# A change to a kernel

A Trainium2 kernel in raw Bass for eight cores. Each change is traced through the code before it is run; then its result is given, and at the end why.

## The inputs

From the reference program:

~~~python
D_MODEL = 1024
BATCH = 4
SEQ = 8192
DEPTH = 2
CHUNK = 64
EXPAND = 2
E_A = EXPAND * D_MODEL // 2
E_B = EXPAND * D_MODEL // 2
A_GROUPS = 8
A_BLOCK = 128
B_GROUPS = 8
CONV_WIDTH = 31
PLE_DIM = 256
NORM_EPS = 1e-6
LN_EPS = 1e-5
N_IN = 3 * E_A + 3 * E_B + 2 * D_MODEL
SPLIT_IDX = [E_A, 2 * E_A, 3 * E_A, 3 * E_A + E_B, 3 * E_A + 2 * E_B,
             3 * E_A + 3 * E_B, 3 * E_A + 3 * E_B + D_MODEL]
def setup_inputs(seed: int = 0) -> dict:
    key = jax.random.key(seed)
    ks = jax.random.split(key, 20)
    f32 = jnp.float32
    nrm = lambda k, shape, scale: jax.random.normal(k, shape, f32) * scale
    return {
        "x": nrm(ks[0], (BATCH, SEQ, D_MODEL), 1.0),
        "p": nrm(ks[1], (DEPTH, BATCH, SEQ, PLE_DIM), 1.0),
        "norm_g": 1.0 + nrm(ks[2], (DEPTH, D_MODEL), 0.05),
        "w_in": nrm(ks[3], (DEPTH, D_MODEL, N_IN), D_MODEL ** -0.5),
        "b_in": nrm(ks[4], (DEPTH, N_IN), 0.02),
        "a_ln_g": 1.0 + nrm(ks[5], (DEPTH, E_A), 0.05),
        "a_ln_b": nrm(ks[6], (DEPTH, E_A), 0.02),
        "a_ws": nrm(ks[7], (DEPTH, A_GROUPS, A_BLOCK, A_BLOCK), A_BLOCK ** -0.5),
        "a_bs": 1.0 + nrm(ks[8], (DEPTH, A_GROUPS, A_BLOCK), 0.1),
        "b_conv_w": nrm(ks[9], (DEPTH, CONV_WIDTH, E_B), CONV_WIDTH ** -0.5),
        "b_conv_b": nrm(ks[10], (DEPTH, E_B), 0.02),
        "b_gn_g": 1.0 + nrm(ks[11], (DEPTH, E_B), 0.05),
        "b_gn_b": nrm(ks[12], (DEPTH, E_B), 0.02),
        "w_pa": nrm(ks[13], (DEPTH, E_A, D_MODEL), E_A ** -0.5),
        "w_pb": nrm(ks[14], (DEPTH, E_B, D_MODEL), E_B ** -0.5),
        "w_out": nrm(ks[15], (DEPTH, D_MODEL, D_MODEL), D_MODEL ** -0.5),
        "ple_norm_g": 1.0 + nrm(ks[16], (DEPTH, D_MODEL), 0.05),
        "w_ple_gate": nrm(ks[17], (DEPTH, D_MODEL, D_MODEL), D_MODEL ** -0.5),
        "w_ple": nrm(ks[18], (DEPTH, PLE_DIM, D_MODEL), PLE_DIM ** -0.5),
        "final_g": 1.0 + nrm(ks[19], (D_MODEL,), 0.05),
    }
~~~

## The kernel

This version passes the check below. Parts that the changes do not touch are left out, as marked.

~~~python
import numpy as np
from contextlib import ExitStack
import concourse.bass as bass
import concourse.mybir as mybir
from concourse.bass_utils import run_bass_kernel_spmd
F32 = mybir.dt.float32
BF16 = mybir.dt.bfloat16
AF = mybir.ActivationFunctionType
ALU = mybir.AluOpType
NCORES = 8
D = 1024
T = 512
PRE = 128
HW = 32
CW = 31
NS = 4
NCONV = 16
LAYER_BLOCKS = ['u0', 'u1', 'za0', 'za1', 'v0', 'v1', 'gt0', 'ab0', 'gt1', 'ab1', 'zb0', 'zb1',
                'ga0', 'pa0', 'ga1', 'pa1', 'gb0', 'gb1', 'pb0', 'pb1', 'out0', 'out1',
                'ple', 'pg0', 'pg1']
NBL = len(LAYER_BLOCKS)
CONV_BLOCKS = ['cw0', 'cw1']
BIDX = {n: i for i, n in enumerate(LAYER_BLOCKS)}
NSB = NBL + 2
NL = 2
WIN_OFF = dict(u=0, v=1024, za=2048, ab=3072, gt=4096, zb=5120, ga=6144, gb=7168)
BCH = {k: v // 128 for k, v in WIN_OFF.items()}
C_BIN = 0
C_NG = 128
C_LNG = 144
C_LNB = 160
C_CB = 176
C_GNG = 192
C_GNB = 208
C_PLEG = 224
C_FG = 240
C_CW = 248
C_FLAG = 760
NCOL = 768
class Ring:
    def __init__(self, n):
        self.uses = [0] * n
        self.among(range(n))
    def among(self, slots):
        self.slots, self.i = list(slots), 0
    def take(self):
        s = self.slots[self.i % len(self.slots)]
        self.i += 1
        self.uses[s] += 1
        return s, self.uses[s] - 1
class Norm:
    def __init__(self, idx, bk, src, nt, gcol, dst):
        self.idx, self.bk, self.src, self.nt, self.gcol, self.dst = idx, bk, src, nt, gcol, dst
class Halo:
    def __init__(self, l, n):
        self.l, self.n = l, n
        self.bk = {}
        self.w = {}
class Pass:
    def __init__(self, f, l, nt, tile, last):
        self.f, self.l, self.nt, self.tile, self.last = f, l, nt, tile, last
        self.xb = f % 2
        self.nb = nt // 128
        self.xl, self.pl = 16 * (f // 2 + f % 2), 16 * (f // 2 + 1)
        self.bk = {}
# ... lines 66 to 70 left out
class Plan:
    def __init__(self, ntile):
        self.banks = Ring(8)
# ... lines 74 to 102 left out
    def norm(self, src, nt, gcol, dst):
        n = Norm(self.norms, self.banks.take(), src, nt, gcol, dst)
        self.norms += 1
        return n
    def norm1(self, p):
        p.n1 = self.norm(('x', p.xb), p.nt, C_NG + p.l * 8, ('Bh', p.xb))
    def final(self, p):
        p.nf = self.norm(('x', p.xb), p.nt, C_FG, ('x', p.xb))
    def group(self, p, name, c, *wkey):
        p.bk[name, c] = self.banks.take()
        if wkey:
            self.used(p.w[wkey], p.bk[name, c])
    def used(self, w, bk):
        w['last'] = bk
    def load(self, p, *key):
        s, use = self.slots.take()
        first = p.l == 0 and key[0] != 'cw' and key not in self.seen
        if first:
            self.seen.add(key)
            self.casts[s] += 1
        else:
            self.loads[s] += 1
        p.w[key] = dict(key=key, p=p, slot=s, use=use, first=first, at=16 * (self.casts if first else self.loads)[s],
                        last=None)
        self.wseq.append(p.w[key])
    def half(self, p, name, hh):
        self.load(p, name, hh)
        for m in range(4):
            self.group(p, name, hh * 4 + m, name, hh)
    def glu_half(self, p, hh):
        for name in ('gt', 'ab'):
            self.half(p, name, hh)
            if p.own_halo:
                for m in range(4):
                    p.own_halo.bk[name, hh * 4 + m] = self.banks.take()
                    self.used(p.w[name, hh], p.own_halo.bk[name, hh * 4 + m])
    def tail(self, p):
        self.half(p, 'pg', 0)
        self.load(p, 'ple')
        for c in range(4):
            self.group(p, 'ple', c, 'ple')
        self.half(p, 'pg', 1)
        for c in range(4, 8):
            self.group(p, 'ple', c, 'ple')
    def layer(self, p):
        q = p.prev
        p.vb0 = self.vblocks
        self.vblocks += p.nb
        self.half(p, 'u', 0)
        if q:
            self.n2(q)
        self.half(p, 'u', 1)
        self.half(p, 'za', 0)
        if q:
            self.tail(q)
        else:
            self.setup = [self.banks.take() for i in range(4)]
        self.half(p, 'za', 1)
        for hh in range(2):
            self.load(p, 'v', hh)
            for b in range(p.nb):
                self.group(p, 'v', (hh, b), 'v', hh)
            if hh == 0 and q and q.l == 1:
                self.final(q)
            if hh == 0 and q and q.tile is None:
                self.halo_of_1 = Halo(1, self.norm(('x', q.xb, q.nt - HW), HW, C_NG + 8, 'Bhh'))
                p.halo_norm = p.next.halo = self.halo_of_1
        for hh in range(2):
            self.glu_half(p, hh)
        for g in range(8):
            self.group(p, 'mix', g)
        for hh in range(2):
            self.half(p, 'zb', hh)
        if p.halo and not p.own_halo:
            for hh in range(2):
                self.half(p.halo, 'gt', hh)
                self.half(p.halo, 'ab', hh)
        for hh in range(2):
            self.load(p, 'cw', hh)
            self.banks.among(range(4))
            for c in range(4 * hh, 4 * hh + 4):
                self.group(p, 'cv', c, 'cw', hh)
            self.banks.among(range(4, 8))
            for name in (('ga', 0), ('pa', 0), 'var', ('ga', 1)) if hh == 0 else (('pa', 1), ('gb', 0), 'var', ('gb', 1)):
                if name == 'var':
                    for c in range(4 * hh, 4 * hh + 4):
                        self.group(p, 'var', c)
                    if hh == 0 and p.next:
                        self.norm1(p.next)
                else:
                    self.half(p, *name)
        self.banks.among(range(8))
        for name in ('pb', 'out'):
            for hh in range(2):
                self.half(p, name, hh)
        if not p.next:
            self.n2(p)
    def n2(self, p):
        p.n2 = self.norm(('x', p.xb), p.nt, C_PLEG + p.l * 8, ('Bh', p.xb))
def build_program(ntile):
    nc = bass.Bass("TRN2", target_bir_lowering=False)
    TOK = T * ntile
    NTOKIN = PRE + TOK
    plan = Plan(ntile)
    passes = plan.passes
    xT_d = nc.dram_tensor("xT", [128, 8, NTOKIN], F32, kind="ExternalInput").ap()
    pT_d = nc.dram_tensor("pT", [NL, 128, 2, NTOKIN], F32, kind="ExternalInput").ap()
    wts_d = nc.dram_tensor("wts", [NL * NBL, 128, 4096], F32, kind="ExternalInput").ap()
    consts_d = nc.dram_tensor("consts", [128, NCOL], F32, kind="ExternalInput").ap()
    wsT_d = nc.dram_tensor("wsT", [128, 2 * 8 * 128], F32, kind="ExternalInput").ap()
    bsrep_d = nc.dram_tensor("bsrep", [128, 2 * 8 * 128], F32, kind="ExternalInput").ap()
    bvrow_d = nc.dram_tensor("bvrow", [1, 2 * 1024], F32, kind="ExternalInput").ap()
    mask_d = nc.dram_tensor("mask", [128, 32], F32, kind="ExternalInput").ap()
    wscr_d = nc.dram_tensor("wscr", [NL * NSB, 128, 4096], BF16).ap()
    x1_d = nc.dram_tensor("x1", [128, 8, TOK], F32).ap()
    ws1_d = nc.dram_tensor("ws1", [128, 1024], BF16).ap()
    bv1_d = nc.dram_tensor("bv1", [128, 1024], BF16).ap()
    ct1_d = nc.dram_tensor("ct1", [128, 1024], F32).ap()
    out_d = nc.dram_tensor("outT", [128, 8, TOK], F32, kind="ExternalOutput").ap()
    es = ExitStack()
    def sb(name, shape, dt):
        return es.enter_context(nc.sbuf_tensor(name, shape, dt))
    def sem(name):
        return es.enter_context(nc.semaphore(name))
    xT = [sb("xT0", [128, 8, T], F32), sb("xT1", [128, 8, T], F32)]
    Bh = [sb("Bh0", [128, 8, T], BF16), sb("Bh1", [128, 8, T], BF16)]
    Bu = sb("Bu", [128, 8, T], BF16)
    Bv = sb("Bv", [128, 8, T], BF16)
# ... lines 231 to 241 left out
    Bhh = sb("Bhh", [128, 8, HW], BF16)
# ... lines 243 to 249 left out
    Eb = sb("Eb", [128, 128], BF16)
    mask = sb("mask_sb", [128, 32], F32)
    ones_bf = sb("ones_bf", [128, 128], BF16)
    j128_bf = sb("j128_bf", [128, 128], BF16)
    nj128_bf = sb("nj128_bf", [128, 128], BF16)
    eps = sb("eps", [128, 2], F32)
    bst = sb("bst", [128, 4, 2, 6], F32)
    bmv = sb("bmv", [128, 4, 2], F32)
    bsd = sb("bsd", [128, 4, 2], F32)
    banks = [es.enter_context(nc.psum_tensor("ps%d" % i, [128, 512], F32)) for i in range(8)]
    filled = [sem("filled%d" % i) for i in range(8)]
    done = [sem("done%d" % i) for i in range(8)]
    wload = [sem("wload%d" % s) for s in range(NS)]
# ... lines 263 to 271 left out
    setup_dve = sem("setup_dve")
# ... lines 273 to 276 left out
    normed = sem("normed")
    za_done = sem("za_done")
    vstat = sem("vstat")
    bstat = sem("bstat")
    vsqrt = sem("vsqrt")
    vscale = sem("vscale")
# ... lines 283 to 298 left out
    def ccol(base, l, k):
        c = base + l * 8 + k
        return consts[:, c:c + 1]
    def bcol(l, ch):
        c = C_BIN + l * 64 + ch
        return consts[:, c:c + 1]
# ... lines 305 to 311 left out
    hsh_flat = hsh[:].rearrange("p a b t -> p (a b t)")
    cw_stage = [hsh_flat[:, 0:4096], hsh_flat[:, 4096:8192]]
    gv = F16[:].rearrange("p (b h) t -> p b (h t)", h=2)
    vhat = Bv[:].rearrange("p (b h) t -> p b (h t)", h=2)
    SETUP_DMA = 16 * 6
    HALF_COPIES = 16 * 16
    SETUP_SMALL, SETUP_ALL = 5, 21
    def norm_in(n, kc):
        if n.src[0] == 'xh':
            return xh[:, kc, :]
        t0 = n.src[2] if len(n.src) > 2 else 0
        return xT[n.src[1]][:, kc, t0:t0 + n.nt]
    def norm_out(n, kc):
        if n.dst == 'Bhh':
            return Bhh[:, kc, :]
        return (Bh if n.dst[0] == 'Bh' else xT)[n.dst[1]][:, kc, :n.nt]
    def widx(w):
        key, li = w['key'], w['p'].l
        if key[0] == 'cw':
            return li * NSB + NBL + key[1]
        return li * NSB + BIDX[key[0] + ''.join(str(k) for k in key[1:])]
# ... lines 333 to 344 left out
    def wview(s, nk=8):
        if nk == 8:
            return wring[:, s, :].rearrange("p (k n) -> p k n", k=8)
        return wring[:, s, 0:2048].rearrange("p (k n) -> p k n", k=2)
    def loaded(h, w):
        h.wait_ge((wcast if w['first'] else wload)[w['slot']], w['at'])
    def tensor_program(h):
        def group(bk, wv, m, rhs, nt, nk=8):
            b, k = bk
            if k:
                h.wait_ge(done[b], k)
            for kc in range(nk):
                ins = h.matmul(banks[b][:, :nt], lhsT=wv[:, kc, m * 128:(m + 1) * 128], rhs=rhs[:, kc, :nt],
                               start=(kc == 0), stop=(kc == nk - 1))
            ins.then_inc(filled[b])
        def halfblock(p, name, hh, rhs, nt):
            w = p.w[name, hh]
            loaded(h, w)
            for m in range(4):
                group(p.bk[name, hh * 4 + m], wview(w['slot']), m, rhs, nt)
# ... lines 365 to 380 left out
        def norm(n):
            b, k = n.bk
            if k:
                h.wait_ge(done[b], k)
            for kc in range(8):
                h.wait_ge(squares, 8 * n.idx + kc + 1)
                ins = h.matmul(banks[b][:, :n.nt], lhsT=ones_bf[:], rhs=By[:, kc, :n.nt],
                               start=(kc == 0), stop=(kc == 7))
            ins.then_inc(filled[b])
        def setup():
            h.wait_ge(setup_dve, SETUP_ALL)
            for i, (b, k) in enumerate(plan.setup):
                l, hh = divmod(i, 2)
                if k:
                    h.wait_ge(done[b], k)
                h.matmul(banks[b][:, :], lhsT=ones_bf[:], rhs=(ws1 if l else wsTbf)[:, hh * 512:(hh + 1) * 512],
                         start=True, stop=True).then_inc(filled[b])
        def glu_half(p, hh):
            for name in ('gt', 'ab'):
                halfblock(p, name, hh, Bh[p.xb], p.nt)
                if p.own_halo:
                    if name == 'gt' and hh == 0:
                        h.wait_ge(normed, 8 * p.own_halo.n.idx + 8)
                    for m in range(4):
                        group(p.own_halo.bk[name, hh * 4 + m], wview(p.w[name, hh]['slot']), m, Bhh, HW)
        def values(p, hh):
            w = p.w['v', hh]
            loaded(h, w)
            wv = wview(w['slot'])
            for blk in range(p.nb):
                b, k = p.bk['v', (hh, blk)]
                if k:
                    h.wait_ge(done[b], k)
                for kc in range(8):
                    h.matmul(banks[b][:, :], lhsT=Bh[p.xb][:, kc, blk * 128:(blk + 1) * 128], rhs=wv[:, kc, :],
                             start=(kc == 0), stop=False)
                h.matmul(banks[b][:, :], lhsT=Eb[:], rhs=bv2[:, hh * 512:hh * 512 + 512],
                         start=False, stop=True).then_inc(filled[b])
        def mix(p):
            h.wait_ge(vhat_done, p.vb0 + p.nb)
            for g in range(8):
                b, k = p.bk['mix', g]
                if k:
                    h.wait_ge(done[b], k)
                for blk in range(p.nb):
                    ins = h.matmul(banks[b][:, blk * 128:(blk + 1) * 128], lhsT=vhat[:, blk, g * 128:(g + 1) * 128],
                                   rhs=wsTbf[:, g * 128:(g + 1) * 128], start=True, stop=True)
                ins.then_inc(filled[b])
# ... lines 429 to 444 left out
        def centre_half(p, hh):
            for c in range(4 * hh, 4 * hh + 4):
                b, k = p.bk['cv', c]
                h.wait_ge(cev, 8 * p.f + c + 1)
                h.matmul(banks[b][:, :p.nt], lhsT=nj128_bf[:], rhs=br[:, c % 4, :p.nt], start=False, stop=True,
                         skip_group_check=True).then_inc(centred)
        def variance_half(p, hh):
            for c in range(4 * hh, 4 * hh + 4):
                b, k = p.bk['var', c]
                if k:
                    h.wait_ge(done[b], k)
                h.wait_ge(csq, 8 * p.f + c + 1)
                h.matmul(banks[b][:, :p.nt], lhsT=j128_bf[:], rhs=br[:, 4 + c % 4, :p.nt],
                         start=True, stop=True).then_inc(filled[b])
        def tail(p):
            halfblock_by_k(p, 'pg', Bh[p.xb], normed, 8 * p.n2.idx)
            w = p.w['ple',]
            loaded(h, w)
            h.wait_ge(pload[p.xb], p.pl)
            for c in range(4):
                group(p.bk['ple', c], wview(w['slot'], 2), c, pbf[:, p.xb], p.nt, 2)
            halfblock(p, 'pg', 1, Bh[p.xb], p.nt)
            for c in range(4, 8):
                group(p.bk['ple', c], wview(w['slot'], 2), c, pbf[:, p.xb], p.nt, 2)
        def layer(p):
            q, hb = p.prev, Bh[p.xb]
            h.wait_ge(normed, 8 * p.n1.idx + 8)
            halfblock(p, 'u', 0, hb, p.nt)
            if q:
                norm(q.n2)
            halfblock(p, 'u', 1, hb, p.nt)
            halfblock(p, 'za', 0, hb, p.nt)
            if q:
                tail(q)
            else:
                setup()
            halfblock(p, 'za', 1, hb, p.nt)
            if q and q.l < p.l:
                h.wait_ge(swapped, 16 * 3)
            values(p, 0)
            if q and q.nf:
                norm(q.nf)
            if p.halo_norm:
                norm(p.halo_norm.n)
            values(p, 1)
            glu_half(p, 0)
            glu_half(p, 1)
            mix(p)
            for hh in range(2):
                halfblock(p, 'zb', hh, hb, p.nt)
            if p.halo and not p.own_halo:
                h.wait_ge(normed, 8 * p.halo.n.idx + 8)
                for hh in range(2):
                    halfblock(p.halo, 'gt', hh, Bhh, HW)
                    halfblock(p.halo, 'ab', hh, Bhh, HW)
            conv_half(p, 0)
            halfblock(p, 'ga', 0, hb, p.nt)
            centre_half(p, 0)
            h.wait_ge(mix_done, 8 * p.f + 8)
            halfblock(p, 'pa', 0, Bu, p.nt)
            variance_half(p, 0)
            if p.next:
                norm(p.next.n1)
            halfblock(p, 'ga', 1, hb, p.nt)
            conv_half(p, 1)
            halfblock(p, 'pa', 1, Bu, p.nt)
            centre_half(p, 1)
            halfblock(p, 'gb', 0, hb, p.nt)
            variance_half(p, 1)
            halfblock(p, 'gb', 1, hb, p.nt)
            halfblock_by_k(p, 'pb', By, cy, 8 * p.f)
            halfblock(p, 'pb', 1, By, p.nt)
            halfblock_by_k(p, 'out', Bu, merged, 8 * p.f)
            halfblock(p, 'out', 1, Bu, p.nt)
        h.wait_ge(setup_dve, SETUP_SMALL)
        norm(passes[0].n1)
        norm(passes[0].halo.n)
        for p in passes:
            layer(p)
        norm(p.n2)
        tail(p)
        norm(p.nf)
    def scalar_program(h):
        def rsqrt(n):
            nt = n.nt
            b, k = n.bk
            r = n.idx % 2
            h.wait_ge(filled[b], k + 1)
            if n.idx >= 2:
                h.wait_ge(normed, 8 * (n.idx - 1))
            h.activation(out=rstd[:, r, :nt], in_=banks[b][:, :nt], func=AF.Ln, bias=eps[:, 0:1],
                         scale=1.0 / D).then_inc(done[b])
            h.wait_ge(done[b], k + 1)
            h.activation(out=rstd[:, r, :nt], in_=rstd[:, r, :nt], func=AF.Exp, scale=-0.5).then_inc(lnexp)
        def square(n, kc):
            h.activation(out=By[:, kc, :n.nt], in_=norm_in(n, kc), func=AF.Square).then_inc(squares)
        def squares_loaded(p):
            if p.f:
                h.wait_ge(xload[p.xb], p.xl)
            else:
                h.wait_ge(xfirst, 16)
            for kc in range(8):
                square(p.n1, kc)
        def squares_out(p):
            for kc in range(8):
                b, k = p.bk['out', kc]
                h.wait_ge(done[b], k + 1)
                square(p.n2, kc)
        def squares_result(n, p):
            for kc in range(8):
                h.wait_ge(x_done, 8 * p.f + kc + 1)
                square(n, kc)
        def glu_half(p, hh):
            for m in range(4):
                c = hh * 4 + m
                b, k = p.bk['gt', c]
                h.wait_ge(filled[b], k + 1)
                if p.prev:
                    h.wait_ge(x_done, 8 * p.prev.f + c + 1)
                h.activation(out=sig[:, c, :p.nt], in_=banks[b][:, :p.nt], func=AF.Sigmoid,
                             bias=bcol(p.l, BCH['gt'] + c)).then_inc(done[b])
            if p.own_halo:
                halo_half(p.own_halo, hh)
        def halo_half(o, hh):
            for c in range(4 * hh, 4 * hh + 4):
                b, k = o.bk['gt', c]
                h.wait_ge(filled[b], k + 1)
                h.activation(out=sigh[:, c, :], in_=banks[b][:, :HW], func=AF.Sigmoid,
                             bias=bcol(o.l, BCH['gt'] + c)).then_inc(done[b])
        def gate_half(p, name, hh):
            prior = dict(ga='ab', gb='pa')[name]
            for c in range(4 * hh, 4 * hh + 4):
                b, k = p.bk[name, c]
                h.wait_ge(filled[b], k + 1)
                ba, ka = p.bk[prior, c]
                h.wait_ge(done[ba], ka + 1)
                h.activation(out=sig[:, c, :p.nt], in_=banks[b][:, :p.nt], func=AF.Sigmoid,
                             bias=bcol(p.l, BCH[name] + c)).then_inc(done[b])
        def conv_copy_half(p, hh):
            for c in range(4 * hh, 4 * hh + 4):
                b, k = p.bk['cv', c]
                h.wait_ge(filled[b], k + 1)
                if hh == 1:
                    h.wait_ge(cy, 8 * p.f + c - 3)
                elif c == 0:
                    h.wait_ge(za_done, 8 * p.f + 8)
                h.activation(out=br[:, c % 4, :p.nt], in_=banks[b][:, :p.nt], func=AF.Identity,
                             bias=ccol(C_CB, p.l, c)).then_inc(cev)
        def conv_square_half(p, hh):
            for c in range(4 * hh, 4 * hh + 4):
                b, k = p.bk['cv', c]
                h.wait_ge(centred, 8 * p.f + c + 1)
                h.activation(out=br[:, 4 + c % 4, :p.nt], in_=banks[b][:, :p.nt], func=AF.Square,
                             bias=ccol(C_CB, p.l, c)).then_inc(csq)
        def conv_rsqrt_half(p, hh):
            nt = p.nt
            for c in range(4 * hh, 4 * hh + 4):
                b, k = p.bk['var', c]
                h.wait_ge(filled[b], k + 1)
                h.activation(out=sdev[:, c % 4, :nt], in_=banks[b][:, :nt], func=AF.Ln,
                             bias=eps[:, 1:2]).then_inc(done[b])
                h.wait_ge(done[b], k + 1)
                h.activation(out=sdev[:, c % 4, :nt], in_=sdev[:, c % 4, :nt], func=AF.Exp,
                             scale=-0.5).then_inc(cexp)
        def conv_silu_half(p, hh):
            for c in range(4 * hh, 4 * hh + 4):
                b, k = p.bk['cv', c]
                h.wait_ge(done[b], k + 1)
                h.activation(out=br[:, c % 4, :p.nt], in_=sdev[:, c % 4, :p.nt], func=AF.Silu,
                             bias=ccol(C_GNB, p.l, c), scale=ccol(C_GNG, p.l, c)).then_inc(csilu)
        def u_half(p, hh):
            for c in range(4 * hh, 4 * hh + 4):
                b, k = p.bk['u', c]
                h.wait_ge(filled[b], k + 1)
                h.activation(out=Bu[:, c, :p.nt], in_=banks[b][:, :p.nt], func=AF.Gelu_apprx_tanh,
                             bias=bcol(p.l, BCH['u'] + c)).then_inc(done[b])
        def za_half(p, hh):
            for c in range(4 * hh, 4 * hh + 4):
                b, k = p.bk['za', c]
                h.wait_ge(filled[b], k + 1)
                if c >= 4:
                    h.wait_ge(za_done, 8 * p.f + c - 3)
                elif p.f:
                    h.wait_ge(cy, 8 * p.f)
                h.activation(out=br[:, c % 4, :p.nt], in_=banks[b][:, :p.nt], func=AF.Silu,
                             bias=bcol(p.l, BCH['za'] + c)).then_inc(done[b])
        def ple_gates(p):
            for c in range(8):
                b, k = p.bk['pg', c]
                h.wait_ge(filled[b], k + 1)
                bb, kb = p.bk['pb', c]
                h.wait_ge(done[bb], kb + 1)
                h.activation(out=sig[:, c, :p.nt], in_=banks[b][:, :p.nt], func=AF.Sigmoid).then_inc(done[b])
        def v_half(p, hh):
            for blk in range(p.nb):
                b, k = p.bk['v', (hh, blk)]
                h.wait_ge(filled[b], k + 1)
                h.activation(out=gv[:, blk, hh * 512:(hh + 1) * 512], in_=banks[b][:, :],
                             func=AF.Gelu_apprx_tanh).then_inc(done[b])
        def v_normalize(p):
            for blk in range(p.nb):
                h.wait_ge(bstat, p.vb0 + blk + 1)
                h.activation(out=bsd[:, blk, 0:1], in_=bmv[:, blk, 1:2], func=AF.Sqrt,
                             bias=eps[:, 1:2]).then_inc(vsqrt)
                h.wait_ge(vscale, 2 * (p.vb0 + blk + 1))
                h.activation(out=vhat[:, blk, :], in_=gv[:, blk, :], func=AF.Identity,
                             bias=bsd[:, blk, 1:2], scale=bsd[:, blk, 0:1]).then_inc(vhat_done)
        def layer(p):
            q = p.prev
            u_half(p, 0)
            if q:
                rsqrt(q.n2)
            u_half(p, 1)
            za_half(p, 0)
            if q:
                ple_gates(q)
            za_half(p, 1)
            if q and q.nf:
                squares_result(q.nf, q)
            if p.halo_norm:
                squares_result(p.halo_norm.n, q)
            v_half(p, 0)
            if q and q.nf:
                rsqrt(q.nf)
            if p.halo_norm:
                rsqrt(p.halo_norm.n)
            v_half(p, 1)
            v_normalize(p)
            glu_half(p, 0)
            glu_half(p, 1)
            for c in range(8):
                b, k = p.bk['zb', c]
                h.wait_ge(filled[b], k + 1)
                h.activation(out=Bv[:, c, :p.nt], in_=banks[b][:, :p.nt], func=AF.Silu,
                             bias=bcol(p.l, BCH['zb'] + c)).then_inc(done[b])
            if p.halo and not p.own_halo:
                halo_half(p.halo, 0)
                halo_half(p.halo, 1)
            if not q:
                h.wait_ge(aside, 16 * 3)
            conv_copy_half(p, 0)
            if p.next:
                squares_loaded(p.next)
            gate_half(p, 'ga', 0)
            conv_square_half(p, 0)
            conv_rsqrt_half(p, 0)
            if p.next:
                rsqrt(p.next.n1)
            gate_half(p, 'ga', 1)
            conv_silu_half(p, 0)
            conv_copy_half(p, 1)
            gate_half(p, 'gb', 0)
            conv_square_half(p, 1)
            conv_rsqrt_half(p, 1)
            gate_half(p, 'gb', 1)
            conv_silu_half(p, 1)
            squares_out(p)
        h.wait_ge(setup_dve, SETUP_SMALL)
        squares_loaded(passes[0])
        rsqrt(passes[0].n1)
# ... lines 705 to 715 left out
    def vector_program(h):
        def norm(n):
            r = n.idx % 2
            h.wait_ge(lnexp, n.idx + 1)
            for kc in range(8):
                h.scalar_tensor_tensor(
                    out=norm_out(n, kc), in0=norm_in(n, kc), scalar=consts[:, n.gcol + kc:n.gcol + kc + 1],
                    in1=rstd[:, r, :n.nt], op0=ALU.mult, op1=ALU.mult).then_inc(normed)
        def glu_half(p, hh):
            if p.tile is not None:
                head_copy(p, hh)
            if p.f:
                h.wait_ge(copies[hh], HALF_COPIES * p.f)
            for c in range(4 * hh, 4 * hh + 4):
                b, k = p.bk['ab', c]
                bg, kg = p.bk['gt', c]
                h.wait_ge(filled[b], k + 1)
                h.wait_ge(done[bg], kg + 1)
                h.scalar_tensor_tensor(
                    out=hglu[:, c, HW:HW + p.nt], in0=banks[b][:, :p.nt], scalar=bcol(p.l, BCH['ab'] + c),
                    in1=sig[:, c, :p.nt], op0=ALU.add, op1=ALU.mult).then_inc(done[b])
        def halo_half(o, hh):
            for c in range(4 * hh, 4 * hh + 4):
                b, k = o.bk['ab', c]
                bg, kg = o.bk['gt', c]
                h.wait_ge(filled[b], k + 1)
                h.wait_ge(done[bg], kg + 1)
                h.scalar_tensor_tensor(
                    out=tails[:, o.l, c, :], in0=banks[b][:, :HW], scalar=bcol(o.l, BCH['ab'] + c),
                    in1=sigh[:, c, :], op0=ALU.add, op1=ALU.mult).then_inc(done[b])
# ... lines 746 to 759 left out
        def tail_copy(p):
            for c in range(8):
                b, k = p.bk['ab', c]
                h.wait_ge(done[b], k + 1)
            h.wait_ge(heads, p.head + 2)
            h.tensor_copy(out=tails[:, p.l], in_=hglu[:, :, T:T + HW]).then_inc(tailed)
        def conv_half(p, hh):
            nt = p.nt
            for c in range(4 * hh, 4 * hh + 4):
                b, k = p.bk['cv', c]
                h.wait_ge(cexp, 8 * p.f + c + 1)
                h.scalar_tensor_tensor(
                    out=sdev[:, c % 4, :nt], in0=banks[b][:, :nt], scalar=ccol(C_CB, p.l, c),
                    in1=sdev[:, c % 4, :nt], op0=ALU.add, op1=ALU.mult).then_inc(done[b])
        def conv_out_half(p, hh):
            nt = p.nt
            if hh == 0 and p.next:
                b, k = p.next.n1.bk
                h.wait_ge(filled[b], k + 1)
            for c in range(4 * hh, 4 * hh + 4):
                h.wait_ge(csilu, 8 * p.f + c + 1)
                h.tensor_tensor(out=By[:, c, :nt], in0=br[:, c % 4, :nt], in1=Bv[:, c, :nt],
                                op=ALU.mult).then_inc(cy)
        def gated_half(p, hh):
            nt = p.nt
            for c in range(4 * hh, 4 * hh + 4):
                b, k = p.bk['pa', c]
                bg, kg = p.bk['ga', c]
                h.wait_ge(filled[b], k + 1)
                h.wait_ge(done[bg], kg + 1)
                h.tensor_tensor(out=F16[:, c, :nt], in0=banks[b][:, :nt], in1=sig[:, c, :nt],
                                op=ALU.mult).then_inc(done[b])
        def za_half(p, hh):
            for c in range(4 * hh, 4 * hh + 4):
                b, k = p.bk['za', c]
                h.wait_ge(done[b], k + 1)
                h.tensor_tensor(out=Bu[:, c, :p.nt], in0=Bu[:, c, :p.nt], in1=br[:, c % 4, :p.nt],
                                op=ALU.mult).then_inc(za_done)
        def v_statistics(p):
            for blk in range(p.nb):
                for a in range(2):
                    b, k = p.bk['v', (a, blk)]
                    h.wait_ge(done[b], k + 1)
                    h.bn_stats(out=bst[:, blk, a, :], in_=gv[:, blk, a * 512:(a + 1) * 512]).then_inc(vstat)
                h.wait_ge(vstat, 2 * (p.vb0 + blk + 1))
                h.bn_aggr(out=bmv[:, blk, :], in_=bst[:, blk, :, :].rearrange("p a n -> p (a n)")).then_inc(bstat)
                h.wait_ge(vsqrt, p.vb0 + blk + 1)
                h.reciprocal(out=bsd[:, blk, 0:1], in_=bsd[:, blk, 0:1]).then_inc(vscale)
                h.wait_ge(vscale, 2 * (p.vb0 + blk) + 1)
                h.scalar_tensor_tensor(out=bsd[:, blk, 1:2], in0=bmv[:, blk, 0:1], scalar=-1.0,
                                       in1=bsd[:, blk, 0:1], op0=ALU.mult, op1=ALU.mult).then_inc(vscale)
        def mixed(p):
            h.wait_ge(za_done, 8 * p.f + 8)
            if p.l:
                h.wait_ge(swapped, 16 * 3)
            for g in range(8):
                b, k = p.bk['mix', g]
                h.wait_ge(filled[b], k + 1)
                h.scalar_tensor_tensor(
                    out=tmp[:, g % 2, :p.nt].rearrange("p (b i) -> p b i", i=128),
                    in0=banks[b][:, :p.nt].rearrange("p (b i) -> p b i", i=128),
                    scalar=ccol(C_LNG, p.l, g),
                    in1=Ct[:, g * 128:(g + 1) * 128].unsqueeze(1).broadcast_to([128, p.nb, 128]),
                    op0=ALU.mult, op1=ALU.add).then_inc(done[b])
                h.wait_ge(done[b], k + 1)
                h.tensor_tensor(out=Bu[:, g, :p.nt], in0=tmp[:, g % 2, :p.nt], in1=Bu[:, g, :p.nt],
                                op=ALU.mult).then_inc(mix_done)
        def ple_add(p):
            for c in range(8):
                b, k = p.bk['ple', c]
                bg, kg = p.bk['pg', c]
                h.wait_ge(filled[b], k + 1)
                h.wait_ge(done[bg], kg + 1)
                h.tensor_tensor(out=tmp[:, c % 2, :p.nt], in0=banks[b][:, :p.nt], in1=sig[:, c, :p.nt],
                                op=ALU.mult).then_inc(done[b])
                h.wait_ge(done[b], k + 1)
                h.tensor_tensor(out=xT[p.xb][:, c, :p.nt], in0=xT[p.xb][:, c, :p.nt], in1=tmp[:, c % 2, :p.nt],
                                op=ALU.add).then_inc(x_done)
        def layer(p):
            q, nt = p.prev, p.nt
            if q:
                norm(q.n2)
            za_half(p, 0)
            if q:
                ple_add(q)
            else:
                setup_sums()
            za_half(p, 1)
            if q and q.nf:
                norm(q.nf)
            if p.halo_norm:
                norm(p.halo_norm.n)
            v_statistics(p)
            if not q:
                h.wait_ge(cw_stored, 16 * 2)
                build_conv(1)
            for hh in range(2):
                if p.own_halo:
                    halo_glu_first(p, hh)
                else:
                    glu_half(p, hh)
            if p.tile is not None and not p.last:
                tail_copy(p)
            mixed(p)
            if p.halo and not p.own_halo:
                halo_half(p.halo, 0)
                halo_half(p.halo, 1)
            gated_half(p, 0)
            conv_half(p, 0)
            if p.next:
                norm(p.next.n1)
            conv_out_half(p, 0)
            gated_half(p, 1)
            conv_half(p, 1)
            conv_out_half(p, 1)
            for c in range(8):
                b, k = p.bk['pb', c]
                bg, kg = p.bk['gb', c]
                h.wait_ge(filled[b], k + 1)
                h.wait_ge(done[bg], kg + 1)
                h.tensor_tensor(out=tmp[:, c % 2, :nt], in0=banks[b][:, :nt], in1=sig[:, c, :nt],
                                op=ALU.mult).then_inc(done[b])
                h.wait_ge(done[b], k + 1)
                h.tensor_tensor(out=Bu[:, c, :nt], in0=F16[:, c, :nt], in1=tmp[:, c % 2, :nt],
                                op=ALU.add).then_inc(merged)
            for c in range(8):
                b, k = p.bk['out', c]
                h.wait_ge(filled[b], k + 1)
                h.tensor_tensor(out=xT[p.xb][:, c, :nt], in0=xT[p.xb][:, c, :nt], in1=banks[b][:, :nt],
                                op=ALU.add).then_inc(done[b])
        def halo_glu_first(p, hh):
            for c in range(4 * hh, 4 * hh + 4):
                b, k = p.bk['ab', c]
                bg, kg = p.bk['gt', c]
                h.wait_ge(filled[b], k + 1)
                h.wait_ge(done[bg], kg + 1)
                h.scalar_tensor_tensor(
                    out=hglu[:, c, HW:HW + p.nt], in0=banks[b][:, :p.nt], scalar=bcol(p.l, BCH['ab'] + c),
                    in1=sig[:, c, :p.nt], op0=ALU.add, op1=ALU.mult).then_inc(done[b])
            halo_half(p.own_halo, hh)
            head_copy(p, hh)
        def build_conv(l):
            for hh in range(2):
                o = C_CW + 256 * l + 128 * hh
                h.tensor_tensor(
                    out=cw_stage[hh].rearrange("p (a b) -> p a b", b=32),
                    in0=mask[:].unsqueeze(1).broadcast_to([128, 128, 32]),
                    in1=consts[:, o:o + 128].unsqueeze(2).broadcast_to([128, 128, 32]),
                    op=ALU.mult).then_inc(cw_built)
        def setup_sums():
            for i, (b, k) in enumerate(plan.setup):
                l, hh = divmod(i, 2)
                h.wait_ge(filled[b], k + 1)
                for gg in range(4):
                    g = hh * 4 + gg
                    c = (ct1 if l else Ct)[:, g * 128:(g + 1) * 128]
                    ins = h.scalar_tensor_tensor(out=c, in0=banks[b][:, gg * 128:(gg + 1) * 128],
                                                 scalar=ccol(C_LNB, l, g), in1=c, op0=ALU.mult, op1=ALU.add)
                ins.then_inc(done[b])
        h.memset(ones_bf[:], 1.0).then_inc(setup_dve)
        h.memset(eps[:, 0:1], 1e-6).then_inc(setup_dve)
        h.memset(eps[:, 1:2], 1e-5).then_inc(setup_dve)
        h.memset(j128_bf[:], 1.0 / 128.0).then_inc(setup_dve)
        h.memset(nj128_bf[:], -1.0 / 128.0).then_inc(setup_dve)
        h.memset(bv_stage[0:33, :], 0.0).then_inc(setup_dve)
        h.memset(hglu[:].rearrange("p b c -> p (b c)"), 0.0).then_inc(setup_dve)
        h.wait_ge(const_dma, 16)
        norm(passes[0].n1)
        norm(passes[0].halo.n)
        h.wait_ge(setup_dma, SETUP_DMA)
        build_conv(0)
        wst3 = wst_stage.rearrange("p (g i) -> p g i", i=128)
        h.memset(wst3[64:128, :, 0:64], 0.0).then_inc(setup_dve)
        h.wait_ge(setup_dve, 8)
        h.tensor_copy(out=wsTbf[:], in_=wst_stage[:, 0:1024]).then_inc(setup_dve)
        h.tensor_copy(out=ws1, in_=wst_stage[:, 1024:2048]).then_inc(setup_dve)
        h.memset(Eb[:], 0.0).then_inc(setup_dve)
        h.wait_ge(setup_dve, 11)
        h.memset(Eb[0:1, :], 1.0).then_inc(setup_dve)
        h.memset(Eb[32:33, :], 1.0).then_inc(setup_dve)
        for l, bv in enumerate((bv2[:], bv1)):
            h.memset(bv, 0.0).then_inc(setup_dve)
        h.wait_ge(setup_dve, 15)
        for l, bv in enumerate((bv2[:], bv1)):
            h.tensor_copy(out=bv[0:33, :], in_=bv_stage[0:33, l * 1024:(l + 1) * 1024]).then_inc(setup_dve)
        h.wait_ge(setup_dve, 17)
        for l, bv in enumerate((bv2[:], bv1)):
            h.tensor_copy(out=bv_hif[0:33, l * 1024:(l + 1) * 1024], in_=bv[0:33, :]).then_inc(setup_dve)
        h.wait_ge(setup_dve, 19)
        for l, bv in enumerate((bv2[:], bv1)):
            h.tensor_tensor(out=bv[32:33, :], in0=bv_stage[32:33, l * 1024:(l + 1) * 1024],
                            in1=bv_hif[32:33, l * 1024:(l + 1) * 1024], op=ALU.subtract).then_inc(setup_dve)
        for p in passes:
            layer(p)
        norm(p.n2)
        ple_add(p)
        norm(p.nf)
    def gpsimd_program(h):
        def convert(i):
            li, blk = divmod(conv_order[i], NSB)
            ncols = 2048 if LAYER_BLOCKS[blk] == 'ple' else 4096
            h.dma_start(out=wscr_d[conv_order[i], :, 0:ncols],
                        in_=wts_d[li * NBL + blk, :, 0:ncols]).then_inc(conv[i % NCONV], 16)
        def load_x(p):
            if p.l == 0:
                col0 = 0 if p.tile is None else PRE + p.tile * T
                src = xT_d[:, :, col0:col0 + p.nt]
            else:
                src = x1_d[:, :, p.tile * T:p.tile * T + T]
            h.dma_start(out=xT[p.xb][:, :, :p.nt], in_=src).then_inc(xload[p.xb], 16)
        def load_p(p):
            col0 = 0 if p.tile is None else PRE + p.tile * T
            h.dma_start(out=pbf[:, p.xb, :, :p.nt], in_=pT_d[p.l, :, :, col0:col0 + p.nt]).then_inc(pload[p.xb], 16)
# ... lines 973 to 988 left out
        def after(p, name, c):
            b, k = p.bk[name, c]
            h.wait_ge(filled[b], k + 1)
        def cast(w):
            if w['after']:
                b, k = w['after']['last']
                h.wait_ge(filled[b], k + 1)
                h.wait_ge(wback[w['slot']], w['at'] - 16)
            ncols = 2048 if w['key'][0] == 'ple' else 4096
            h.dma_start(out=wring[:, w['slot'], 0:ncols],
                        in_=wts_d[BIDX[''.join(str(k) for k in w['key'])], :, 0:ncols]).then_inc(wcast[w['slot']], 16)
# ... lines 1000 to 1031 left out
    def sync_program(h):
        first = passes[0]
        h.dma_start(out=xT[0][:], in_=xT_d[:, :, PRE:PRE + T]).then_inc(xfirst, 16)
        h.dma_start(out=consts[:], in_=consts_d).then_inc(const_dma, 16)
        h.dma_start(out=xh[:], in_=xT_d[:, :, PRE - HW:PRE]).then_inc(xhload, 16)
        h.dma_start(out=mask[:], in_=mask_d).then_inc(setup_dma, 16)
        h.dma_start(out=wst_stage, in_=wsT_d).then_inc(setup_dma, 16)
        h.dma_start(out=Ct[:], in_=bsrep_d[:, 0:1024]).then_inc(setup_dma, 16)
        h.dma_start(out=ct1, in_=bsrep_d[:, 1024:2048]).then_inc(setup_dma, 16)
        h.wait_ge(setup_dve, 6)
        h.dma_start(out=bv_stage[0:1, :], in_=bvrow_d).then_inc(setup_dma, 16)
        h.dma_start(out=bv_stage[32:33, :], in_=bvrow_d).then_inc(setup_dma, 16)
        def store_conv_weights(l):
            for hh in range(2):
                h.wait_ge(cw_built, 2 * l + hh + 1)
                h.dma_start(out=wscr_d[l * NSB + NBL + hh, :, :], in_=cw_stage[hh]).then_inc(cw_stored, 16)
        def set_aside():
            for b, k in plan.setup:
                h.wait_ge(done[b], k + 1)
            h.wait_ge(setup_dve, SETUP_ALL)
            h.dma_start(out=ws1_d, in_=ws1).then_inc(aside, 16)
            h.dma_start(out=bv1_d, in_=bv1).then_inc(aside, 16)
            h.dma_start(out=ct1_d, in_=ct1).then_inc(aside, 16)
# ... lines 1055 to 1104 left out
        def _(h):
            tensor_program(h)
        @block.scalar
        def _(h):
            scalar_program(h)
        @block.vector
        def _(h):
            vector_program(h)
        @block.gpsimd
        def _(h):
            gpsimd_program(h)
        @block.sync
        def _(h):
            sync_program(h)
    es.close()
    return nc
def _wblock(w, c0):
    return np.ascontiguousarray(w[:, c0:c0 + 512].reshape(8, 128, 512).transpose(1, 0, 2)).reshape(128, 4096)
# ... lines 1123 to 1129 left out
        base, hh = n[:-1], int(n[-1])
# ... lines 1131 to 1136 left out
def _colT(v):
    return np.ascontiguousarray(np.asarray(v, np.float32).reshape(-1, 128).T)
# ... lines 1139 to 1152 left out
def _feature_major(a):
    nt = a.shape[0]
    return np.ascontiguousarray(a.reshape(nt, -1, 128).transpose(2, 1, 0))
_PROG_CACHE = {}
def _get_prog(ntile):
    if ntile not in _PROG_CACHE:
        _PROG_CACHE[ntile] = build_program(ntile)
    return _PROG_CACHE[ntile]
def _make_in_maps(layers, xs, inp):
    B, S, _ = xs.shape
    half = S // 2
# ... lines 1164 to 1171 left out
    for core in range(2 * B):
# ... lines 1173 to 1187 left out
def _gather(results, B, S):
    half = S // 2
    out = np.empty((B, S, D), np.float32)
    for core in range(2 * B):
        b, hf = core // 2, core % 2
        o = np.asarray(results[core]["outT"])
        out[b, hf * half:(hf + 1) * half] = o.transpose(2, 1, 0).reshape(half, D)
    return out
def _run(layers, xs, inp):
    B, S, _ = xs.shape
    nc = _get_prog(S // 2 // T)
    in_maps = _make_in_maps(layers, xs, inp)
    res = run_bass_kernel_spmd(nc, in_maps, core_ids=list(range(2 * B)))
    return _gather(res.results, B, S)
def kernel(**inputs):
    inp = {k: np.asarray(v) for k, v in inputs.items()}
    x = np.asarray(inp['x'], np.float32)
    return _run([0, 1], x, inp)
~~~

## The check

Each version is built for the chip and then run in the instruction-level simulator with its race detector on. The run must end, and the outputs must be finite and agree with the reference within bounds. A version can fail by a data race, a semaphore race, a deadlock, NaN or inf, wrong values, a read of memory that it has not written, or a refusal by the build. The simulator fills memory that was never written with NaN and refuses most reads of bytes that still belong to an earlier tile.

## Change 1, to the kernel above

~~~diff
--- before.py
+++ after.py
@@ -169,9 +169,9 @@
                 p.halo_norm = p.next.halo = self.halo_of_1
         for hh in range(2):
             self.glu_half(p, hh)
-        for g in range(8):
-            self.group(p, 'mix', g)
         for hh in range(2):
+            for g in range(4 * hh, 4 * hh + 4):
+                self.group(p, 'mix', g)
             self.half(p, 'zb', hh)
         if p.halo and not p.own_halo:
             for hh in range(2):
@@ -253,6 +253,7 @@
     j128_bf = sb("j128_bf", [128, 128], BF16)
     nj128_bf = sb("nj128_bf", [128, 128], BF16)
     eps = sb("eps", [128, 2], F32)
+    dummy = sb("dmy_sb", [128, 2], F32)
     bst = sb("bst", [128, 4, 2, 6], F32)
     bmv = sb("bmv", [128, 4, 2], F32)
     bsd = sb("bsd", [128, 4, 2], F32)
@@ -315,7 +316,7 @@
     vhat = Bv[:].rearrange("p (b h) t -> p b (h t)", h=2)
     SETUP_DMA = 16 * 6
     HALF_COPIES = 16 * 16
-    SETUP_SMALL, SETUP_ALL = 5, 21
+    SETUP_SMALL, SETUP_ALL = 6, 22
     def norm_in(n, kc):
         if n.src[0] == 'xh':
             return xh[:, kc, :]
@@ -416,9 +417,9 @@
                              start=(kc == 0), stop=False)
                 h.matmul(banks[b][:, :], lhsT=Eb[:], rhs=bv2[:, hh * 512:hh * 512 + 512],
                          start=False, stop=True).then_inc(filled[b])
-        def mix(p):
+        def mix_half(p, hh):
             h.wait_ge(vhat_done, p.vb0 + p.nb)
-            for g in range(8):
+            for g in range(4 * hh, 4 * hh + 4):
                 b, k = p.bk['mix', g]
                 if k:
                     h.wait_ge(done[b], k)
@@ -489,8 +490,8 @@
             values(p, 1)
             glu_half(p, 0)
             glu_half(p, 1)
-            mix(p)
             for hh in range(2):
+                mix_half(p, hh)
                 halfblock(p, 'zb', hh, hb, p.nt)
             if p.halo and not p.own_halo:
                 h.wait_ge(normed, 8 * p.halo.n.idx + 8)
@@ -525,6 +526,8 @@
         tail(p)
         norm(p.nf)
     def scalar_program(h):
+        def ln_table():
+            h.activation(out=dummy[:, 1:2], in_=dummy[:, 0:1], func=AF.Ln)
         def rsqrt(n):
             nt = n.nt
             b, k = n.bk
@@ -598,6 +601,7 @@
                              bias=ccol(C_CB, p.l, c)).then_inc(csq)
         def conv_rsqrt_half(p, hh):
             nt = p.nt
+            ln_table()
             for c in range(4 * hh, 4 * hh + 4):
                 b, k = p.bk['var', c]
                 h.wait_ge(filled[b], k + 1)
@@ -642,11 +646,10 @@
                 h.activation(out=gv[:, blk, hh * 512:(hh + 1) * 512], in_=banks[b][:, :],
                              func=AF.Gelu_apprx_tanh).then_inc(done[b])
         def v_normalize(p):
+            h.wait_ge(bstat, p.vb0 + p.nb)
+            h.activation(out=bsd[:, 0:p.nb, 0], in_=bmv[:, 0:p.nb, 1], func=AF.Sqrt, bias=eps[:, 1:2]).then_inc(vsqrt)
+            h.wait_ge(vscale, 2 * (p.f + 1))
             for blk in range(p.nb):
-                h.wait_ge(bstat, p.vb0 + blk + 1)
-                h.activation(out=bsd[:, blk, 0:1], in_=bmv[:, blk, 1:2], func=AF.Sqrt,
-                             bias=eps[:, 1:2]).then_inc(vsqrt)
-                h.wait_ge(vscale, 2 * (p.vb0 + blk + 1))
                 h.activation(out=vhat[:, blk, :], in_=gv[:, blk, :], func=AF.Identity,
                              bias=bsd[:, blk, 1:2], scale=bsd[:, blk, 0:1]).then_inc(vhat_done)
         def layer(p):
@@ -669,8 +672,8 @@
             if p.halo_norm:
                 rsqrt(p.halo_norm.n)
             v_half(p, 1)
+            glu_half(p, 0)
             v_normalize(p)
-            glu_half(p, 0)
             glu_half(p, 1)
             for c in range(8):
                 b, k = p.bk['zb', c]
@@ -693,8 +696,8 @@
             gate_half(p, 'ga', 1)
             conv_silu_half(p, 0)
             conv_copy_half(p, 1)
+            conv_square_half(p, 1)
             gate_half(p, 'gb', 0)
-            conv_square_half(p, 1)
             conv_rsqrt_half(p, 1)
             gate_half(p, 'gb', 1)
             conv_silu_half(p, 1)
@@ -803,11 +806,11 @@
                     h.bn_stats(out=bst[:, blk, a, :], in_=gv[:, blk, a * 512:(a + 1) * 512]).then_inc(vstat)
                 h.wait_ge(vstat, 2 * (p.vb0 + blk + 1))
                 h.bn_aggr(out=bmv[:, blk, :], in_=bst[:, blk, :, :].rearrange("p a n -> p (a n)")).then_inc(bstat)
-                h.wait_ge(vsqrt, p.vb0 + blk + 1)
-                h.reciprocal(out=bsd[:, blk, 0:1], in_=bsd[:, blk, 0:1]).then_inc(vscale)
-                h.wait_ge(vscale, 2 * (p.vb0 + blk) + 1)
-                h.scalar_tensor_tensor(out=bsd[:, blk, 1:2], in0=bmv[:, blk, 0:1], scalar=-1.0,
-                                       in1=bsd[:, blk, 0:1], op0=ALU.mult, op1=ALU.mult).then_inc(vscale)
+            h.wait_ge(vsqrt, p.f + 1)
+            h.reciprocal(out=bsd[:, 0:p.nb, 0], in_=bsd[:, 0:p.nb, 0]).then_inc(vscale)
+            h.wait_ge(vscale, 2 * p.f + 1)
+            h.scalar_tensor_tensor(out=bsd[:, 0:p.nb, 1], in0=bmv[:, 0:p.nb, 0], scalar=-1.0,
+                                   in1=bsd[:, 0:p.nb, 0], op0=ALU.mult, op1=ALU.mult).then_inc(vscale)
         def mixed(p):
             h.wait_ge(za_done, 8 * p.f + 8)
             if p.l:
@@ -917,6 +920,7 @@
                                                  scalar=ccol(C_LNB, l, g), in1=c, op0=ALU.mult, op1=ALU.add)
                 ins.then_inc(done[b])
         h.memset(ones_bf[:], 1.0).then_inc(setup_dve)
+        h.memset(dummy[:], 1.0).then_inc(setup_dve)
         h.memset(eps[:, 0:1], 1e-6).then_inc(setup_dve)
         h.memset(eps[:, 1:2], 1e-5).then_inc(setup_dve)
         h.memset(j128_bf[:], 1.0 / 128.0).then_inc(setup_dve)
@@ -930,22 +934,22 @@
         build_conv(0)
         wst3 = wst_stage.rearrange("p (g i) -> p g i", i=128)
         h.memset(wst3[64:128, :, 0:64], 0.0).then_inc(setup_dve)
-        h.wait_ge(setup_dve, 8)
+        h.wait_ge(setup_dve, 9)
         h.tensor_copy(out=wsTbf[:], in_=wst_stage[:, 0:1024]).then_inc(setup_dve)
         h.tensor_copy(out=ws1, in_=wst_stage[:, 1024:2048]).then_inc(setup_dve)
         h.memset(Eb[:], 0.0).then_inc(setup_dve)
-        h.wait_ge(setup_dve, 11)
+        h.wait_ge(setup_dve, 12)
         h.memset(Eb[0:1, :], 1.0).then_inc(setup_dve)
         h.memset(Eb[32:33, :], 1.0).then_inc(setup_dve)
         for l, bv in enumerate((bv2[:], bv1)):
             h.memset(bv, 0.0).then_inc(setup_dve)
-        h.wait_ge(setup_dve, 15)
+        h.wait_ge(setup_dve, 16)
         for l, bv in enumerate((bv2[:], bv1)):
             h.tensor_copy(out=bv[0:33, :], in_=bv_stage[0:33, l * 1024:(l + 1) * 1024]).then_inc(setup_dve)
-        h.wait_ge(setup_dve, 17)
+        h.wait_ge(setup_dve, 18)
         for l, bv in enumerate((bv2[:], bv1)):
             h.tensor_copy(out=bv_hif[0:33, l * 1024:(l + 1) * 1024], in_=bv[0:33, :]).then_inc(setup_dve)
-        h.wait_ge(setup_dve, 19)
+        h.wait_ge(setup_dve, 20)
         for l, bv in enumerate((bv2[:], bv1)):
             h.tensor_tensor(out=bv[32:33, :], in0=bv_stage[32:33, l * 1024:(l + 1) * 1024],
                             in1=bv_hif[32:33, l * 1024:(l + 1) * 1024], op=ALU.subtract).then_inc(setup_dve)
@@ -1038,7 +1042,7 @@
         h.dma_start(out=wst_stage, in_=wsT_d).then_inc(setup_dma, 16)
         h.dma_start(out=Ct[:], in_=bsrep_d[:, 0:1024]).then_inc(setup_dma, 16)
         h.dma_start(out=ct1, in_=bsrep_d[:, 1024:2048]).then_inc(setup_dma, 16)
-        h.wait_ge(setup_dve, 6)
+        h.wait_ge(setup_dve, 7)
         h.dma_start(out=bv_stage[0:1, :], in_=bvrow_d).then_inc(setup_dma, 16)
         h.dma_start(out=bv_stage[32:33, :], in_=bvrow_d).then_inc(setup_dma, 16)
         def store_conv_weights(l):
~~~

### Trace

1. Hunks in order.
 - Plan.layer: `mix` banks are taken in two halves, each before its `zb` half.
 - `dummy` [128,2] F32, 8 bytes per partition.
 - `SETUP_SMALL, SETUP_ALL` become 6, 22.
 - Tensor: `mix` becomes `mix_half(p, hh)`; the layer runs mix 0-3, zb0, mix 4-7, zb1.
 - Scalar: `ln_table` writes `dummy[:, 1:2]`, called at the head of `conv_rsqrt_half`.
 - `v_normalize`: one Sqrt over all blocks, one `vsqrt` per pass, and a wait for `vscale` 2*(f+1).
 - Scalar layer: `glu_half(p, 0)` moves before `v_normalize`; `conv_square_half(p, 1)` moves before `gate_half(p, 'gb', 0)`.
 - `v_statistics`: one reciprocal and one scalar_tensor_tensor per pass.
 - Vector setup: one more memset on `setup_dve`; the later waits rise by one. Sync wait 6 becomes 7.

2. Setup counts. The increments are ones 1, dummy 2, eps 3 and 4, j128 5, nj128 6, bv_stage 7, hglu 8, wst3 9. The wait for 9 covers the wst3 memset. Then wsTbf 10, ws1 11, Eb 12; wait 12. Eb rows give 13 and 14, bv memsets 15 and 16; wait 16. Copies reach 18, hif copies 20, subtracts 22, which equals `SETUP_ALL`. Sync's 7 covers bv_stage. All agree.

3. `dummy`: does anything read it before it is written? Scalar begins with `h.wait_ge(setup_dve, SETUP_SMALL)`, now 6, and the memset is increment 2. The write of column 1 has no increment. Is the second call's write ordered behind the first? Between them, `conv_rsqrt_half` issues a later Ln with `then_inc(done[b])` and waits `h.wait_ge(done[b], k + 1)`. The Trainium skill calls the ScalarE queue strict FIFO, so that later completion stands behind the first dummy write. Closed.

4. Batched layer-norm statistics. For pass f=0 with nb=4, vector issues 8 bn_stats and 4 bn_aggr, and `bstat` reaches 4. Scalar waits for `p.vb0 + p.nb` = 4, then Sqrt raises `vsqrt` to 1. Vector waits for 1, and the reciprocal raises `vscale` to 1. The wait for 2*0+1 = 1 holds, and the second operation raises it to 2. Scalar waits for 2. For f=1 the targets are vsqrt 2, vscale 3, then 4. Each value has one meeting increment. Operand shapes are [128, nb] throughout, with a step along the free dimension only. The next pass's Sqrt overwrites `bsd` after scalar's own vhat reads, which scalar's later wait for the `done` of its own Ln in `conv_rsqrt_half` covers, and after vector's last read, which the `vscale` wait covered.

5. Does moving `glu_half(p, 0)` ahead of `v_normalize` make a cycle? Vector sits in `v_statistics` at `h.wait_ge(vsqrt, p.f + 1)` and cannot reach its own GLU work. Scalar's GLU half needs `filled` of gt 0-3 and, with an own halo, of the halo gt groups, plus `x_done` of the previous pass. `x_done` comes from `ple_add`, which precedes `v_statistics` on vector. The eight most recent `v` groups are released by scalar's `v_half`. Halo gt takes the other four banks, also released there. Tensor may then stall at ab0 or its halo, but those reuse gt banks that scalar itself releases. No `done` from vector's GLU is needed by gt0. The second half does need it, but by then `v_normalize` has been issued. No cycle. From the second pass on, `sig` is guarded by the same `x_done` wait.

6. Square before gb gates. `conv_square_half(p, 1)` needs `centred` 8f+5 to 8f+8, from `centre_half(p, 1)`, which tensor issues after pa1 and before gb0. The pa1 banks come from slots 4-7 and follow ga1, released by scalar's earlier `gate_half(p, 'ga', 1)`. Centre needs `cev` from `conv_copy_half(p, 1)`, which scalar issues just before. The `br` slots 4-7 were last read by `variance_half(p, 0)`, whose `filled` scalar already waited on in `conv_rsqrt_half(p, 0)`. It closes.

7. Bank progress with the split mix. Say mix 0-3 take slots s..s+3, and zb 0-3 take the other four. Mix 4-7 return to s..s+3 and wait for vector's `done` of mix 0-3. zb 4-7 wait for scalar's `done` of zb 0-3. Vector and scalar visit them in that order, so no deadlock and the plan order matches the tensor order.

8. Which SBUF bytes does the split mix read? `vhat = Bv[:].rearrange("p (b h) t -> p b (h t)", h=2)`, so `vhat[:, blk, 0:512]` is `Bv[:, 2*blk, :]` and `vhat[:, blk, 512:1024]` is `Bv[:, 2*blk+1, :]`. `mix_half(p, 0)` reads g*128 for g=0..3, the even chunks 0, 2, 4, 6. `mix_half(p, 1)` reads g=4..7, the odd chunks 1, 3, 5, 7.
 Scalar's zb loop writes `out=Bv[:, c, :p.nt]` for c=0..7, its only wait being `h.wait_ge(filled[b], k + 1)` for that zb group. In the old order all eight mix groups precede zb0 on tensor, so the fill of zb c=0 came after every vhat read, matmuls completing in program order.
 In the new order, zb c=0..3 are filled before mix g=4..7 are issued. With nt=512, zb c=1 lets scalar overwrite `Bv[:, 1, :]`, which mix g=4..7 at blk=0 still has to read as lhsT. zb c=3 overwrites `Bv[:, 3, :]`, which the same groups read at blk=1.

9. Does anything else order these? `mix_half(p, 1)` waits for `vhat_done`, already met, and for `done` of banks last used by mix 0-3, which vector increments. Neither orders it against scalar's zb writes. Scalar waits for no `filled` of mix 4-7 and no `mix_done` in this loop. The `done` of zb 0-3 is awaited only by the later zb 4-7 groups. So the read of chunks 1 and 3 by TensorE and the write by ScalarE are unordered in every pass. In a one-block pass with nt=128, zb c=1 writes `Bv[:, 1, 0:128]`, exactly the g=4 columns of blk=0, so the overlap holds there too.

10. Weighing. The counters, the dummy tile, the batched statistics and the scalar reorders all close. The shared storage of `vhat` and the zb output does not: the split lets SiLU results land in odd vhat chunks that the second mix half has yet to read. Wrong mix values are a likely consequence, but the unordered accesses come first, in the very first pass. The forecast is a data race on `Bv` between scalar's zb activation and tensor's mix 4-7 matmuls.

Verdict before the run: it fails with a data race (chance of passing: 3 in 100).

### Result

The version failed with a data race.

~~~text
RaceCondition: Single-core race (core 0)
WRITE(Bv) without proper synchronization with prior op READ(Bv) which is PE instruction #525, but this WRITE is only synchronized with PE instructions through #508.
Prior Instruction I-666 :  PE Matmult out=[dt.float32@ps6_set:[[512, 128], [1, 128]]] in=[dt.bfloat16@wsTbf_set+512:[[1024, 128], [1, 128]], dt.bfloat16@Bv_set+512:[[4096, 128], [1, 128]]] start_tensor_calc=True stop_tensor_calc=True tile_size=(128, 128) tile_position=(0, 0) 
Current Instruction I-23197 : ACT Activation out=[dt.bfloat16@Bv_set+512:[[4096, 128], [1, 512]]] in=[dt.float32@ps3_set:[[512, 128], [1, 512]], dt.float32@consts_sb_set+41:[[768, 128], [1, 1]], 1, 0] func=ActivationFunctionType.Silu  update:S[done3]++1
~~~

## Trying a fix

Steps 8 and 9 found it. ACT I-23197 reads `ps3` with bias column 41, zb c=1 of layer 0, and writes `Bv_set+512`, chunk 1. PE #525 is mix g=4, block 0, into `ps6`. Zb c=1 ends at #508, c=2 at #516 and c=3 at #524. Scalar must wait for mix 7's fill before c=1.

~~~diff
--- before.py
+++ after.py
@@ -678,4 +678,7 @@
             for c in range(8):
                 b, k = p.bk['zb', c]
+                if c == 1:
+                    bm, km = p.bk['mix', 7]
+                    h.wait_ge(filled[bm], km + 1)
                 h.wait_ge(filled[b], k + 1)
                 h.activation(out=Bv[:, c, :p.nt], in_=banks[b][:, :p.nt], func=AF.Silu,
~~~

Mix 7 is the last reader of `vhat`, and TensorE completes in order, so its `filled` covers every odd-chunk read; c=0 touches only chunk 0, read by mix 0-3 before zb0. The new risk is a deadlock. Mix 4-7 need only vector's `done` of mix 0-3, which the old zb 0-3 fills needed too, and no zb `done`. That should close. A fault hidden in the reordered scalar work is the remaining doubt. Chance of passing: 90 in 100.

The patched version passed the check.

The run confirms that waiting for the fill of mix 7 orders zb c=1 and, through scalar's program order, c=3 behind every odd-chunk read, with no deadlock; the patched version was not run on a chip. It cures the fault and keeps the split. It gives up any overlap of scalar's zb 1-3 with mix 4-7. Issuing all eight mix groups before zb 0, in plan and tensor, would also order them, but undo the split.

## Why change 1 failed

The deciding rule comes from the code and the message: a matmul's read and another engine's write of the same SBUF bytes need an order, and a wait for `filled` covers TensorE only through the group that raised it. Before the change all eight mix groups preceded zb 0, so each zb fill stood behind every vhat read. A chip could be harmed: engines synchronise only by semaphores, so SiLU values could enter the mix (not run).

The trace in hindsight. The forecast was right. Steps 8 and 9 decided it: odd vhat chunks against zb 1 and 3, with only `filled` awaited.

Step 5: "those reuse gt banks" holds only with an own halo; otherwise ab0 takes the other four banks, which `v_half` releases when nb=4. There "The second half does need it" is true of ab1 but not of gt1, which takes gt0's banks, released by scalar. Its "eight most recent" presumes nb=4; a one-block pass has two `v` groups. Step 8: "filled before mix g=4..7 are issued": matmuls start and complete in order, but no wait holds the issue for the fill. Step 9: "chunks 1 and 3 [...] in every pass" fails for one block, where only chunk 1 is read. The setup counts recount correctly, and the patched version passed with them and with the scalar reorders in place.

To carry over. When matmul groups that read a buffer are moved behind groups whose fill lets another engine overwrite it, map each group's slice through the buffer's view and check that each write is still ordered behind the last read of the bytes it overwrites.
